# A change to a kernel

A Trainium2 kernel in Tile. Each change is traced through the code before it is run; then its result is given, and at the end why.

## The inputs

From the reference program:

~~~python
D_MODEL = 1024
BATCH = 1
SEQ = 512
DEPTH = 1
PLE_DIM = 256
CONV_WIDTH = 1024
CONV_K = 3
N_HEADS = 4
QK_DIM = 1024
V_DIM = 2048
DK = QK_DIM // N_HEADS
DV = V_DIM // N_HEADS
CHUNK = 64
EPS = 1e-6
SPLIT_SIZES = (CONV_WIDTH, CONV_WIDTH, CONV_WIDTH, CONV_WIDTH,
               QK_DIM, QK_DIM, V_DIM, V_DIM, V_DIM, N_HEADS, N_HEADS,
               D_MODEL, D_MODEL)
N_IN = sum(SPLIT_SIZES)
SPLIT_POINTS = tuple(int(s) for s in np.cumsum(SPLIT_SIZES)[:-1])
kernel_name = "hybrid_shortconv_mlstm_gated_merge"
_drawn_inputs = setup_inputs
def setup_inputs(seed: int = 0) -> dict:
    key = jax.random.key(seed)
    ks = jax.random.split(key, 16)
    nrm = jax.random.normal
    f32 = jnp.float32
    x = nrm(ks[0], (BATCH, SEQ, D_MODEL), f32)
    p = nrm(ks[1], (DEPTH, BATCH, SEQ, PLE_DIM), f32)
    g_mix = 1.0 + 0.02 * nrm(ks[2], (DEPTH, D_MODEL), f32)
    w_in = nrm(ks[3], (DEPTH, D_MODEL, N_IN), f32) * D_MODEL ** -0.5
    conv_w = nrm(ks[4], (DEPTH, CONV_K, CONV_WIDTH), f32) * CONV_K ** -0.5
    conv_b = 0.02 * nrm(ks[5], (DEPTH, CONV_WIDTH), f32)
    w_a_out = nrm(ks[6], (DEPTH, CONV_WIDTH, D_MODEL), f32) * CONV_WIDTH ** -0.5
    gb_noise = 0.1 * nrm(ks[7], (DEPTH, 2 * N_HEADS), f32)
    f_offset = jnp.concatenate([jnp.zeros((N_HEADS,), f32), jnp.linspace(3.0, 6.0, N_HEADS, dtype=f32)])
    b_gates = gb_noise + f_offset
    g_head = 1.0 + 0.02 * nrm(ks[8], (DEPTH, V_DIM), f32)
    w_b_out = nrm(ks[9], (DEPTH, V_DIM, D_MODEL), f32) * V_DIM ** -0.5
    w_o = nrm(ks[10], (DEPTH, D_MODEL, D_MODEL), f32) * D_MODEL ** -0.5
    g_ple = 1.0 + 0.02 * nrm(ks[11], (DEPTH, D_MODEL), f32)
    w_ple_gate = nrm(ks[12], (DEPTH, D_MODEL, D_MODEL), f32) * D_MODEL ** -0.5
    w_ple = nrm(ks[13], (DEPTH, PLE_DIM, D_MODEL), f32) * PLE_DIM ** -0.5
    g_final = 1.0 + 0.02 * nrm(ks[14], (D_MODEL,), f32)
    return {"x": x, "p": p, "g_mix": g_mix, "w_in": w_in, "conv_w": conv_w,
            "conv_b": conv_b, "w_a_out": w_a_out, "b_gates": b_gates,
            "g_head": g_head, "w_b_out": w_b_out, "w_o": w_o, "g_ple": g_ple,
            "w_ple_gate": w_ple_gate, "w_ple": w_ple, "g_final": g_final}
def setup_inputs(seed=0):
    import zlib
    import numpy as np
    out = dict(_drawn_inputs(seed))
    spreads = {}
    factors = {'g_mix': 4.185,
     'conv_b': 44.696,
     'g_head': 64.0,
     'g_ple': 64.0,
     'g_final': 8.251,
     'p': 8.0,
     'w_ple_gate': 8.0,
     'w_ple': 8.0}
    for name, (base, spread) in spreads.items():
        noise = np.random.default_rng([zlib.crc32(name.encode()), seed]).standard_normal(out[name].shape)
        drawn = base * np.exp(spread * noise) if base else spread * noise
        out[name] = __import__('jax').numpy.asarray(drawn.astype(out[name].dtype))
    for name, factor in factors.items():
        out[name] = (out[name] * factor).astype(out[name].dtype)
    return out
~~~

## The kernel

This version passes the check below. Parts that the changes do not touch are left out, as marked.

~~~python
from collections import deque
from contextlib import ExitStack
import concourse.bass as bass
import concourse.tile as tile
from concourse import mybir
from concourse.masks import make_identity
from concourse._compat import with_exitstack
F32 = mybir.dt.float32
F32R = mybir.dt.float32r
AF = mybir.ActivationFunctionType
ALU = mybir.AluOpType
P = 128
S = 512
NT = S // P
D = 1024
KT = D // P
PLE = 256
NH = 4
DK = 256
DV = 512
EPS = 1e-6
NEG = -1e30
XA, BA, CA, ZA = 0, 1024, 2048, 3072
Q, K, V, O, ZB = 4096, 5120, 6144, 8192, 10240
IG, GA, GB = 12288, 12296, 13320
HC = 4
HH = HC // 2
CW = 512
NRAW = 4
@with_exitstack
def hybrid_block(ctx, tc, x, p, g_mix, w_in, conv_w, conv_b, w_a_out, b_gates, g_head,
# ... lines 32 to 34 left out
    ET = mybir.EngineType
    ctx.enter_context(tc.manual_schedule(engines={ET.PE, ET.Activation, ET.DVE, ET.Pool}))
    const = ctx.enter_context(tc.tile_pool(name="const", bufs=1))
    wraw = ctx.enter_context(tc.tile_pool(name="wraw", bufs=NRAW))
    wsplit = ctx.enter_context(tc.tile_pool(name="wsplit", bufs=2))
    ps_mm = ctx.enter_context(tc.tile_pool(name="ps_mm", bufs=4, space=bass.MemoryType.PSUM))
    ps_x = ctx.enter_context(tc.tile_pool(name="ps_x", bufs=4, space=bass.MemoryType.PSUM))
    dram = ctx.enter_context(tc.tile_pool(name="dram", bufs=1, space=bass.MemoryType.DRAM))
    def open_pool(name, bufs=1, **kw):
        c = tc.tile_pool(name=name, bufs=bufs, reuse_waits="tile", **kw)
        return c, c.__enter__()
    def close(*cs):
        for c in cs:
            c.__exit__(None, None, None)
# ... lines 49 to 55 left out
    H2 = S // 2
    def chunk(view, k0, pieces):
        got, pos = [], 0
        for c, n in pieces:
            got.append((view[:, k0:k0 + HC, c:c + n], slice(0, HC), slice(pos, pos + n)))
            pos += n
        chunks.append(got)
        return len(chunks) - 1
    def block(view, pieces, halves=(0, HC)):
        for k0 in halves:
            operands.append((chunk(view, k0, pieces), []))
    def pair(view, p1, p2, on_dve=0):
        where = ((p1, 0), (p1, HC), (p2, HC), (p2, 0)) if on_dve == 2 else ((p1, 0), (p1, HC), (p2, 0), (p2, HC))
        b11, b21, b12, b22 = (chunk(view, k, p) for p, k in where)
        if on_dve == 2:
            b12, b22 = b22, b12
        e2, e3 = (dve if on_dve >= n else None for n in (2, 1))
        t3 = [(b12, b22, e3)]
        operands.extend([(b11, [(b11, b12, None)]), (b21, [] if e3 else t3), (b11, [(b11, b22, e2)]),
                         (b22, t3 if e3 else []), (b11, [(b11, b21, e2)]), (b12, []), (b11, [])])
# ... lines 76 to 108 left out
    for i, (r, add) in enumerate(operands):
        last_use[r] = i
        for to, c, eng in add:
# ... lines 112 to 115 left out
    raws, splits, pieces, active, fresh = {}, {}, deque(), [], []
    def load_raw(between=None):
        i = state["raw"]
        state["raw"] += 1
        raws[i] = spare[i] if i in spare else wraw.tile([P, HC, CW], F32, name=f"wraw{i}", tag="wraw")
        for src, ks, cs in chunks[i]:
            nc.sync.dma_start(raws[i][:, ks, cs], src)
            if between:
                between = between()
        if i in begun:
            active.append(begin_sum(i))
    def add_chunk(to, c, ks):
        for src, _, cs in chunks[c]:
            nc.gpsimd.dma_start(raws[to][:, ks, cs], src[:, ks, :], accum_op=ALU.add)
    def begin_sum(i):
        yield
        yield
        for h in range(2):
            add_chunk(i, begun[i], slice(HH * h, HH * h + HH))
    def load_free():
        while state["raw"] < len(chunks):
            i = state["raw"]
            if (spare[i] is None) if i in spare else (sum(c not in spare for c in raws) >= NRAW):
                break
            load_raw()
    def split_tiles(i, h):
        parts = [wsplit.tile([P, HH, CW], F32R, name=f"w{u}{i}{h}", tag=f"w{u}{h}", align_bytes=256)
                 for u in ("hi", "lo")]
        splits.setdefault(i, []).append(parts)
        return raws[operands[i][0]][:, HH * h:HH * h + HH, :], *parts
    def split_half(i, h, e_lo=None):
        t, hi, lo = split_tiles(i, h)
        act.activation(hi, t, AF.Copy)
        (e_lo or dve).tensor_tensor(lo, t, hi.bitcast(F32), ALU.subtract)
        ks = slice(HH * h, HH * h + HH)
        for to, c, eng in operands[i][1]:
            if eng is not None:
                eng.tensor_tensor(raws[to][:, ks, :], raws[to][:, ks, :], raws[c][:, ks, :], ALU.add)
            else:
                add_chunk(to, c, ks)
        if h == 1:
            done(i)
    def done(i):
        for c in [c for c in raws if last_use[c] == i]:
            del raws[c]
        load_free()
    def queue_split():
        i = state["split"]
        if i < len(operands):
            state["split"] = i + 1
            pieces.extend((i, h) for h in range(2))
    def next_operand(follow=True):
        i = state["use"]
        state["use"] += 1
        while pieces:
            split_half(*pieces.popleft())
        if follow:
            queue_split()
        got = splits.pop(i)
        return [[got[kt // HH][u][:, kt % HH, :] for kt in range(HC)] for u in range(2)]
    def tick():
        new = [g for g in fresh if not next(g, True)]
        fresh.clear()
        if pieces:
            split_half(*pieces.popleft())
        active[:] = [g for g in active if not next(g, True)] + new
    def step(*some):
        tick()
        fresh.extend(g for g in some if g is not None)
    def drain():
        while active or fresh:
            tick()
    def mm3(ps, a, b, first, last, **kw):
        pe.matmul(ps, lhsT=a[0], rhs=b[0], start=first, stop=False, **kw)
        pe.matmul(ps, lhsT=a[0], rhs=b[1], start=False, stop=False, **kw)
        pe.matmul(ps, lhsT=a[1], rhs=b[0], start=False, stop=last, **kw)
    def cut(hi, lo, src, scale=None):
        if scale is None:
            act.activation(hi, src, AF.Copy)
            dve.tensor_tensor(lo, src, hi.bitcast(F32), ALU.subtract)
        else:
            act.activation(hi, src, AF.Copy, scale=scale)
            dve.scalar_tensor_tensor(lo, src, scale, hi.bitcast(F32), ALU.mult, ALU.subtract)
    def newton(e, a, r):
        dve.tensor_tensor(e, a, r, ALU.mult)
        dve.tensor_tensor(e, e, r, ALU.mult)
        dve.tensor_scalar(e, e, -0.5, 1.5, ALU.mult, ALU.add)
    ident = const.tile([P, P], F32, name="ident")
    make_identity(nc, ident)
    cmask = const.tile([P, P], F32, name="cmask")
# ... lines 206 to 208 left out
    mhalf = const.tile([P, NT], F32, name="mhalf")
    pool.memset(mhalf, -0.5)
    ones = const.tile([P, 1], F32, name="ones")
    dve.memset(ones, 1.0)
    nmr = const.tile([64, S], F32R, name="nmr", align_bytes=256)
    pool.memset(nmr.bitcast(F32), 0.0)
    sel = const.tile([64, NH, P], F32R, name="sel", align_bytes=256)
    pool.memset(sel.bitcast(F32), 0.0)
    ple_d = dram.tile([P, NT, D], F32, name="ple_d")
    yt_d = [dram.tile([P, 2, HC, H2], F32, name=f"yt_d{h}") for h in range(NH)]
    qk_d = {h: dram.tile([P, 4, S], F32, name=f"qk_d{h}") for h in (1, 3)}
    sg_d = [dram.tile([P, NT, CW], F32, name=f"sg_d{g}") for g in range(4)]
    z_d = {h: dram.tile([P, NT, DV], F32, name=f"z_d{h}") for h in (1, 3)}
    hn_ctx, hnp = open_pool("hn", side="right")
    hn_hi = hnp.tile([P, KT, S], F32R, name="hn_hi", align_bytes=256)
    hn_lo = hnp.tile([P, KT, S], F32R, name="hn_lo", align_bytes=256)
    hn = (hn_hi, hn_lo)
    hs_ctx, hsp = open_pool("hs", side="right")
    hs = {i: [hsp.tile([P, HC, H2], F32R, name=f"hs{i}{u}", align_bytes=256) for u in range(2)] for i in (1, 0, 3, 2)}
    tp_ctx, tp = open_pool("temps")
    def temp(tag, name=None, dt=F32):
        return tp.tile([P, S], dt, name=name or tag, tag=tag, bufs={"c": 3}.get(tag, 2))
    order = ["ma", "mb"]
    def bank(m, tag=None):
        return ps_mm.tile([P, S], F32, name="mm", tag=tag or order[m // 2], bufs=2)
    def block_fm(post=None):
        pss = [None] * 4
        for c in range(2):
            w = next_operand()
            for m in range(4):
                if c == 0:
                    pss[m] = bank(m)
                for kt in range(HC):
                    mm3(pss[m], [u[kt][:, m * P:(m + 1) * P] for u in w], [u[:, c * HC + kt, :] for u in hn],
                        c == 0 and kt == 0, c == 1 and kt == HC - 1)
                step(post(m, pss[m]) if c == 1 else None)
    def block_tm(lhs, post):
        pss = [None] * NT
        for c, (parts, k0) in enumerate(lhs):
            w = next_operand()
            for t in range(NT):
                if c == 0:
                    pss[t] = bank(t)
                for kt in range(HC):
                    mm3(pss[t], [u[:, k0 + kt, t * P:(t + 1) * P] for u in parts], [u[kt] for u in w],
                        c == 0 and kt == 0, c == len(lhs) - 1 and kt == HC - 1)
                step(post(t, pss[t]) if c == len(lhs) - 1 else None)
    def strassen(lhs, sink, fm=False, groups=1, place=None, at_once=False):
        acc, bb, cc, sn, sv = ([None, None] for _ in range(5))
        def product(j, banks, tag, task):
            for g in range(groups):
                w = next_operand()
                x = lhs[j * groups + g]
                for i in range(2):
# ... lines 263 to 273 left out
                    step(task(i) if g == groups - 1 else None)
        def snap(to, i, tag, src, scale):
            to[i] = temp(tag)
            act.activation(to[i], src, AF.Copy, scale=scale)
        def out(u, v, op, n, t):
            c = place(n, t) if place else temp("c")
            dve.tensor_tensor(c, u, v, op)
            return c
        def t1(i):
            snap(sn, i, "s", acc[i], 1.0)
            yield
        def t2(i):
            c = out(sn[i], bb[i], ALU.add, 0, i)
            yield
            yield from sink(0, i, c)
        def t3(i):
            snap(sv, i, "v", cc[i], 1.0)
            yield
        def t5(i):
            snap(sn, i, "s", acc[i], -1.0)
            c = out(sn[i], cc[i], ALU.subtract, 1, i)
            yield
            yield from sink(1, i, c)
        def t6(i):
            snap(sn, i, "s", acc[i], -1.0)
            c = out(sn[i], sv[i], ALU.subtract, 1, 2 + i)
            if not at_once:
                yield
            yield from sink(1, 2 + i, c)
# ... lines 303 to 311 left out
    def sink_conv(c, u, v, ya, ct):
# ... lines 313 to 316 left out
        def taps(f):
            to = v[:, part[f]]
            dve.tensor_scalar(to, u[:, f, 2:], w[f][2], None, ALU.mult)
            for j in range(2):
                dve.scalar_tensor_tensor(to, u[:, f, j:j + H2], w[f][j], to, ALU.mult, ALU.add)
        def put(src, h):
            if not ya:
                ya.extend(hp.tile([P, KT, S], F32R, name=f"ya{i}", tag=t, align_bytes=256) for i, t in enumerate(("qk", "vv")))
            to = [t[:, c:c + 2, h * H2:(h + 1) * H2] for t in ya]
            src = src.rearrange("p (f s) -> p f s", f=2)
            act.activation(to[0], src, AF.Copy)
            yield
            dve.tensor_tensor(to[1], src, to[0].bitcast(F32), ALU.subtract)
        def split(t):
            return t.rearrange("p (f s) -> p f s", f=2)
        def first(i, src):
            if i == 0:
                held["x"] = src
                return
            dve.memset(u[:, :, :2], 0.0)
            dve.tensor_tensor(u[:, :, 2:], split(held["x"]), split(src), ALU.mult)
            for f in range(2):
                yield
                taps(f)
        def second(i, src):
            if i == 0:
                for f in range(2):
                    dve.scalar_tensor_tensor(v[:, part[f]], v[:, part[f]], b[f], src[:, part[f]], ALU.add, ALU.mult)
                return
            z = temp("e", "cz")
            act.activation(z, src, AF.Sigmoid)
            dve.tensor_tensor(v, v, src, ALU.mult)
            yield
            dve.tensor_tensor(v, v, z, ALU.mult)
            yield
            yield from put(v, 0)
        def third(i, src):
            if i == 0:
                held["b"] = src
                return
            z = temp("e", "cz")
            act.activation(z, src, AF.Sigmoid)
            g = held["g"] = ct[0]
            dve.tensor_tensor(g, held["b"], src, ALU.mult)
            yield
            dve.tensor_tensor(g, g, z, ALU.mult)
        def fourth(i, src):
            if i == 0:
                held["x"] = ct[1]
                act.activation(held["x"], src, AF.Copy)
                yield
                return
            dve.tensor_copy(u[:, :, :2], u[:, :, H2:])
            dve.tensor_tensor(u[:, :, 2:], split(held["x"]), split(src), ALU.mult)
            g = held["g"]
# ... lines 372 to 377 left out
            yield
            yield from put(g, 1)
        def sink(n, t, src):
            yield from ((first, fourth), (second, third))[n][t // 2](t % 2, src)
        return sink
    start_ctx, sp = open_pool("start")
    pin = sp.tile([P, NT, PLE], F32, name="pin", tag="hsf0", align_bytes=256)
# ... lines 385 to 388 left out
    raws[0] = wraw.tile([P, HC, CW], F32, name="wraw0", tag="wraw")
    def load_ple(n):
        for src, ks, cs in chunks[0][2 * n:2 * n + 2]:
            nc.sync.dma_start(raws[0][:, ks, cs], src)
# ... lines 393 to 395 left out
    def keep_warm(n):
        for _ in range(n):
            pe.matmul(warm, lhsT=hn_lo[:, 0, :P], rhs=hn_lo[:, 0, :], start=True, stop=True)
    keep_warm(6)
    pT = [sp.tile([P, 2, S], F32R, name=f"pT{i}", tag="pT" if i else "hsf1", align_bytes=256) for i in range(2)]
    wg = sp.tile([P, KT, P], F32R, name="wg", align_bytes=256)
    prow = sp.tile([64, P], F32, name="prow")
    wg_raw = sp.tile([P, KT, 2 * NH], F32, name="wg_raw")
    bg = sp.tile([NH, 2], F32, name="bg")
    ss = sp.tile([P, NT], F32, name="ss")
    tmp = [sp.tile([P, NT], F32, name=f"rtmp{i}") for i in range(3)]
    ples = [temp(u, f"ple{i}") for i, u in enumerate("cccessvv")]
    xin = sp.tile([P, NT, D], F32, name="xin", tag="xin")
    hnf = sp.tile([P, KT, S], F32, name="hnf")
    sq = hnf[:, 0:2, :].rearrange("p k s -> p (k s)")
    x_v = x[0].rearrange("(t p) d -> p t d", p=P)
    for i in range(2):
# ... lines 413 to 416 left out
    load_raw()
    nc.gpsimd.dma_start(prow[0:8, :], g_mix[0].rearrange("(c p) -> c p", p=P))
    nc.gpsimd.dma_start(prow[8:32, :], conv_w[0].rearrange("j (c p) -> (j c) p", p=P))
    nc.gpsimd.dma_start(prow[32:40, :], conv_b[0].rearrange("(c p) -> c p", p=P))
    nc.gpsimd.dma_start(prow[40:56, :], g_head[0].rearrange("(c p) -> c p", p=P))
    nc.gpsimd.dma_start(prow[56:64, :], g_ple[0].rearrange("(c p) -> c p", p=P))
    nc.gpsimd.dma_start(wg_raw, w_in_v[:, :, IG:IG + 2 * NH])
    nc.gpsimd.dma_start(bg, b_gates[0].rearrange("(g h) -> h g", g=2))
    prm = const.tile([P, 64], F32, name="prm")
    gm = prm[:, 0:8]
# ... lines 427 to 431 left out
    def turn_p(k):
        pt = bank(k)
        for t in range(NT):
            pe.transpose(pt[:, t * P:(t + 1) * P], pin[:, t, k * P:(k + 1) * P], ident)
        return pt
    def square_x(t):
        act.activation(sq, xin[:, t, :], AF.Square, accum_out=ss[:, t:t + 1])
    def power_x(t):
        dve.tensor_scalar(tmp[0][:, t:t + 1], ss[:, t:t + 1], 1.0 / D, EPS, ALU.mult, ALU.add)
        pool.tensor_tensor(tmp[1][:, t:t + 1], tmp[0][:, t:t + 1], mhalf[:, :1], ALU.pow)
    def scale_x(t):
        a, r, e = (u[:, t:t + 1] for u in tmp)
        dve.scalar_tensor_tensor(e, r, a, r, ALU.mult, ALU.mult)
        dve.tensor_scalar(e, e, -0.5, 1.5, ALU.mult, ALU.add)
        dve.tensor_scalar(xin[:, t, :], xin[:, t, :], r, e, ALU.mult, ALU.mult)
    def turn_x(k):
        pt = ps_x.tile([P, S], F32, name="pt", tag="x")
        for t in range(NT):
            pe.transpose(pt[:, t * P:(t + 1) * P], xin[:, t, k * P:(k + 1) * P], ident)
        cut(hn_hi[:, k, :], hn_lo[:, k, :], pt, gm[:, k:k + 1])
    def join_x(k):
        dve.tensor_tensor(hnf[:, k:k + 2, :], hn_hi[:, k:k + 2, :].bitcast(F32), hn_lo[:, k:k + 2, :].bitcast(F32), ALU.add)
    def keep_ple(t, n, ps, on_dve=False):
        u = ples[4 * n + t]
        if on_dve:
            dve.tensor_copy(u, ps)
        else:
            act.activation(u, ps, AF.Copy)
    for h in range(2):
        split_tiles(0, h)
    def split_quarter(q, e_lo):
        hi, lo = (u[:, q % HH, :] for u in splits[0][q // HH])
        raw = raws[0][:, q, :]
        act.activation(hi, raw, AF.Copy)
        e_lo.tensor_tensor(lo, raw, hi.bitcast(F32), ALU.subtract)
    def quarter(q):
        hi, lo = (u[:, q % HH, :] for u in splits[0][q // HH])
        return hi, lo, raws[0][:, q, :]
    def low(hi, lo, src):
        dve.tensor_tensor(lo, src, hi.bitcast(F32), ALU.subtract)
    ptp = turn_p(0)
    dve.tensor_copy(pT[0][:, 0, :], ptp)
    hi, lo, raw = quarter(0)
    act.activation(hi, raw, AF.Copy)
    low(pT[0][:, 0, :], pT[1][:, 0, :], ptp)
    low(hi, lo, raw)
# ... lines 478 to 489 left out
    def ple_part(ps, n, k, t):
        mm3(ps, [u[:, k, t * P:(t + 1) * P] for u in pT], [whi[2 * n + k], wlo[2 * n + k]], k == 0, k == 1)
    pss = [ps_x.tile([P, S], F32, name="mmp", tag="x") for t in range(NT)]
    for i, (a, b) in enumerate(((pT[0], whi), (pT[1], whi), (pT[0], wlo))):
        for t in range(NT):
            pe.matmul(pss[t], lhsT=a[:, 0, t * P:(t + 1) * P], rhs=b[0], start=i == 0, stop=False)
    for t in range(NT):
        ple_part(pss[t], 0, 1, t)
    power_x(0)
    keep_ple(0, 0, pss[0], True)
    power_x(1)
    for hi, lo, raw in quarters:
        act.activation(hi, raw, AF.Copy)
        low(hi, lo, raw)
    keep_ple(1, 0, pss[1])
# ... lines 505 to 516 left out
    pt = ps_x.tile([P, S], F32, name="pt", tag="x")
# ... lines 518 to 530 left out
        src = wg_raw[:, :, g * NH:(g + 1) * NH]
# ... lines 532 to 536 left out
    for n in range(2):
        for t in range(NT):
            nc.sync.dma_start(ple_d[:, t, n * CW:(n + 1) * CW], ples[4 * n + t])
    load_free()
    pss = [bank(m) for m in range(4)]
# ... lines 542 to 544 left out
    for h in range(2):
        for m in range(4):
            for kt in range(HH):
                mm3(pss[m], [u[:, kt, m * P:(m + 1) * P] for u in w[h]], [u[:, h * HH + kt, :] for u in hn],
                    h == 0 and kt == 0, False)
            if h == 0:
                turn_x(HC + m)
# ... lines 552 to 555 left out
    def left():
        a11, a12 = (hnf[:, c * HC:(c + 1) * HC, :H2] for c in range(2))
        a21, a22 = (hnf[:, c * HC:(c + 1) * HC, H2:] for c in range(2))
        hsf = [sp.tile([P, HC, H2], F32, name=f"hsf{i}", tag=f"hsf{i}", align_bytes=256) for i in range(2)]
        yield
# ... lines 561 to 566 left out
        low = None
        for i, src, scale in ((0, hsf[0], 1.0), (3, a12, 1.0), (1, hsf[1], -1.0), (2, a21, 1.0)):
            act.activation(hs[i][0], src, AF.Copy, scale=scale)
            if low:
                dve.scalar_tensor_tensor(*low)
            low = (hs[i][1], src, scale, hs[i][0].bitcast(F32), ALU.mult, ALU.subtract)
            yield
        dve.scalar_tensor_tensor(*low)
    hq = [[u[:, c * HC:(c + 1) * HC, v * H2:(v + 1) * H2] for u in hn] for c, v in ((0, 0), (1, 0), (1, 1))]
    hn_lhs = [hq[0], hq[1], hs[0], hs[3], hs[1], hs[2], hq[2]]
    def keep_qk(m, ps, wait=None):
        u = temp("eevv"[m], "qk_s")
        act.activation(u, ps, AF.Copy)
        if wait is None:
            nc.gpsimd.dma_start(qk_d[1][:, m, :], u)
        else:
            wait.append(u)
        yield
    rows = sp.tile([NH, 8, S], F32, name="rows", tag="xin")
    li, lf, la, u1, off, bcf, ul0f, mxf = (rows[:, i, :] for i in range(8))
    bc, ul0, mx, lfv = (u.rearrange("h (t l) -> h t l", l=P) for u in (bcf, ul0f, mxf, lf))
    PAIR = {(j, t): t * (t + 1) // 2 + j for t in range(NT) for j in range(t + 1)}
    ul = rows[:, 2:5, :].rearrange("h a b -> h (a b)").rearrange("h (n s) -> h n s", s=P)
    mrow = lf
    carry = const.tile([NH, NT], F32, name="carry")
    def gate_rows():
# ... lines 593 to 598 left out
        act.activation(la, lf, AF.Abs)
        act.activation(la, la, AF.Exp, scale=-1.0)
        yield
        dve.tensor_scalar(u1, la, 1.0, None, ALU.add)
# ... lines 603 to 612 left out
        yield
        act.activation(ul[:, 0, :], ul0[:, 0, :], AF.Copy)
        for t in range(1, NT):
            n0, n1 = PAIR[(0, t - 1)], PAIR[(0, t)]
            act.activation(ul[:, n1:n1 + t, :], ul[:, n0:n0 + t, :], AF.Identity, bias=bc[:, t - 1, P - 1:P])
            act.activation(ul[:, n1 + t, :], ul0[:, t, :], AF.Copy)
        for t in range(NT):
            if t == 0:
# ... lines 621 to 625 left out
            if t % 2:
                yield
        act.activation(nmr[0:NH], mxf, AF.Copy, scale=-1.0)
        dve.scalar_tensor_tensor(mrow, mxf, -1.0, bcf, ALU.mult, ALU.subtract)
        yield
        ptc = ps_x.tile([P, S], F32, name="ptc", tag="x")
# ... lines 632 to 636 left out
        yield
        act.activation(colsb, ptc[:, :56], AF.Copy)
    colsb = const.tile([P, 56], F32, name="colsb")
    enm = const.tile([P, NT, NH], F32, name="enm")
    cols = const.tile([P, 8, NT], F32, name="cols")
    w = next_operand()
    psg = ps_x.tile([P, S], F32, name="psg", tag="x")
    for k in range(KT):
        pe.matmul(psg, lhsT=wg[:, k, :], rhs=hn_hi[:, k, :], start=k == 0, stop=False)
        pe.matmul(psg, lhsT=wg[:, k, :], rhs=hn_lo[:, k, :], start=False, stop=k == KT - 1)
    active.append(gate_rows())
    active.append(left())
    for m in range(4):
        for kt in range(HC):
            mm3(pss[m], [u[kt][:, m * P:(m + 1) * P] for u in w], [u[:, HC + kt, :] for u in hn],
                False, kt == HC - 1)
        step(keep_qk(m, pss[m]))
    def sink_gate(g):
        def sink(n, t, src):
            sg = temp("e", "sg") if n == 0 and t > 1 else src
            act.activation(sg, src, AF.Sigmoid)
            nc.scalar.dma_start(sg_d[g + n][:, t, :], sg)
            yield
        return sink
    qk_0 = []
    block_fm(lambda m, ps: keep_qk(m, ps, qk_0))
    drain()
    close(start_ctx)
    POFF = [0, 512, 896, 1152]
    T0 = [0, 128, 256, 384]
    def ptile(u, j, t):
        a = POFF[j] + (t - j) * P
        return u[:, a:a + P]
    def turn(h, y):
        yc = hp.tile([P, 2, 2, HC, H2], F32, name="yc", tag="vv", align_bytes=256)[:, 0]
        pts = {}
        for i in range(3):
            for v in range(2 * i - 2, 2 * i) if i else ():
                act.activation(yc[:, :, v, :], pts[v].rearrange("p (h s) -> p h s", h=2), AF.Copy,
                               scale=gh[:, 4 * h + v:4 * h + v + 1])
            for v in range(2 * i, 2 * i + 2) if i < 2 else ():
                pts[v] = ps_x.tile([P, S], F32, name="pty", tag="x")
                for t in range(NT):
                    pe.transpose(pts[v][:, t * P:(t + 1) * P], y[:, t, v * P:(v + 1) * P], ident)
            if i < 2:
                yield
        nc.gpsimd.dma_start(yt_d[h], yc)
    def qk_tile():
        both = hp.tile([P, 2, 4, S], F32R, name="qk", tag="qk", align_bytes=256)
        return [both[:, i] for i in range(2)]
    def recut(h, qk):
        for _ in range(7):
            yield
        raw = hp.tile([P, 2, 4, S], F32, name="qk_raw", tag="vv", align_bytes=256)[:, 0]
# ... lines 691 to 700 left out
    def scores(h, qk, pr, pp, done):
# ... lines 702 to 709 left out
        pnb = ps_x.tile([P, S], F32, name="pnb", tag="x")
        pe.matmul(pnb, lhsT=sel[:, h, :], rhs=nmr, start=True, stop=True)
        yield
        negb = hq2.tile([P, S], F32, name="negb")
        act.activation(negb, pnb, AF.Copy)
        negd = hq2.tile([P, NT, P], F32, name="negd")
        dve.tensor_tensor(negd, negb.rearrange("p (t l) -> p t l", l=P),
# ... lines 717 to 720 left out
        for k in range(NT + 3):
            if k < NT:
                t0 = min(T0[k], 256)
                sc[k] = ps_x.tile([P, S], F32, name="sc", tag="x")
                for d in range(2):
                    mm3(sc[k][:, t0:S], [u[:, 2 + d, k * P:(k + 1) * P] for u in qk],
                        [u[:, d, t0:S] for u in qk], d == 0, d == 1)
                e[k] = temp("e")
                for t in range(k, NT):
                    c = 4 * PAIR[(k, t)] + h
                    src = negd[:, t, :] if t == k else negb[:, t * P:(t + 1) * P]
                    act.activation(e[k][:, t * P:(t + 1) * P], src, AF.Exp, bias=colsb[:, c:c + 1])
            sl = {j: slice(POFF[j], POFF[j] + S - T0[j]) for j in range(k - 3, k) if 0 <= j < NT}
            if k - 2 in sl:
                act.activation(pr[0][:, sl[k - 2]], pp[:, sl[k - 2]], AF.Copy)
            if k - 3 in sl:
                dve.tensor_tensor(pr[1][:, sl[k - 3]], pp[:, sl[k - 3]], pr[0][:, sl[k - 3]].bitcast(F32), ALU.subtract)
            if k - 1 in sl:
                j = k - 1
                dve.scalar_tensor_tensor(pp[:, sl[j]], sc[j][:, T0[j]:], DK ** -0.5, e[j][:, T0[j]:], ALU.mult, ALU.mult)
            if k - 3 in sl and k - 3 > 0:
                pool.tensor_tensor(pp[:, T0[k - 3]:S], pp[:, T0[k - 3]:S], pp[:, sl[k - 3]], ALU.add)
            yield
            if k == NT:
                done()
    def head(h, qk):
        vv = []
        def sink_qk(n, t, src):
            fs, ps = slice(2 * (t % 2), 2 * (t % 2) + 2), slice(t // 2 * H2, (t // 2 + 1) * H2)
            src = src.rearrange("p (f s) -> p f s", f=2)
            if n == 1:
                nc.gpsimd.dma_start(qk_d[h + 1][:, fs, ps], src)
                return
            if not qk:
                qk.extend(qk_tile())
            cut(*[u[:, fs, ps] for u in qk], src)
            yield
        if h == 2:
            strassen(hn_lhs, sink_qk, True)
        pr = [hq2.tile([P, 1280], F32R, name=f"pr{i}", align_bytes=256) for i in range(2)]
        pp = hq2.tile([P, 1280], F32, name="pp")
        gt = []
        def sink_vo(n, t, src):
            if n == 0:
                if not vv:
                    both = hp.tile([P, 2, NT, DV], F32R, name="vv", tag="vv", align_bytes=256)
                    vv.extend(both[:, i] for i in range(2))
                act.activation(vv[0][:, t, :], src, AF.Copy)
                if t < 2:
                    yield
                dve.tensor_tensor(vv[1][:, t, :], src, vv[0][:, t, :].bitcast(F32), ALU.subtract)
            elif h % 2:
                so = temp("e", "so")
                act.activation(so, src, AF.Sigmoid)
                dve.tensor_tensor(gt[0][:, t, :], gt[0][:, t, :], so, ALU.mult)
# ... lines 776 to 778 left out
        def scored():
            both = hp.tile([P, 2, NT, DV], F32, name="gty", tag="qk", align_bytes=256)
            gt.extend(both[:, i] for i in range(2))
            if h % 2:
                nc.gpsimd.dma_start(gt[0], z_d[h])
        active.append(scores(h, qk, pr, pp, scored))
        strassen(hn_lhs, sink_vo)
        gt, y = gt
        den, dabs, inv, hss, hr, *htmp = (cols[:, i, :] for i in range(8))
        def denominators(psd):
            dve.tensor_copy(den, psd[:, :NT])
            dve.scalar_tensor_tensor(dabs, den, -1.0, den, ALU.mult, ALU.max)
            dve.tensor_tensor(dabs, dabs, enm[:, :, h], ALU.max)
            dve.reciprocal(inv, dabs)
            yield
        def weighted_sum(t, ps):
            dve.tensor_scalar(y[:, t, :], ps, inv[:, t:t + 1], None, ALU.mult)
            junk = temp("e", "junk")
            act.activation(junk, y[:, t, :], AF.Square, accum_out=hss[:, t:t + 1])
            yield
        late = []
        for t in range(NT):
            ps = ps_x.tile([P, S], F32, name="pv", tag="x")
            for j in range(t + 1):
                mm3(ps, [ptile(u, j, t) for u in pr], [u[:, j, :] for u in vv], j == 0, j == t)
            if t == 1:
                psd = ps_x.tile([P, S], F32, name="psd", tag="x")
                for i in range(NT):
                    pe.matmul(psd[:, i:i + 1], lhsT=pp[:, i * P:(i + 1) * P], rhs=ones, start=True, stop=True)
            late.append(weighted_sum(t, ps))
            if t == 0:
                step()
# ... lines 811 to 813 left out
        def norm(t):
            dve.scalar_tensor_tensor(y[:, t, :], y[:, t, :], hr[:, t:t + 1], gt[:, t, :], ALU.mult, ALU.mult)
        def rsqrt():
            a, r, e = htmp
            dve.tensor_scalar(a, hss, 1.0 / DV, EPS, ALU.mult, ALU.add)
            pool.tensor_tensor(r, a, mhalf, ALU.pow)
            yield
            newton(e, a, r)
            dve.tensor_tensor(hr, r, e, ALU.mult)
            for t in range(NT) if h % 2 else ():
                norm(t)
                if t == 1:
                    yield
        def sink_z(n, t, src):
            sz = temp("e", "sz")
            act.activation(sz, src, AF.Sigmoid)
            if n == 1:
                dve.tensor_tensor(src, sz, src, ALU.mult)
                nc.gpsimd.dma_start(z_d[h + 1][:, t, :], src)
                yield
                return
            dve.tensor_tensor(sz, sz, src, ALU.mult)
            dve.tensor_tensor(gt[:, t, :], gt[:, t, :], sz, ALU.mult)
            yield
            norm(t)
            yield
        active.append(rsqrt())
        if h % 2 == 0:
            strassen(hn_lhs, sink_z)
        return y
    def finish(h, y, wait):
        for _ in range(wait):
            yield
        yield from turn(h, y)
    hp_ctx, hp = open_pool("heads")
    hq_ctx, hq2 = open_pool("scores")
    qks = [qk_tile()] + [[] for _ in range(3)]
    for h in range(NH):
        y = head(h, qks[h])
        active.append(finish(h, y, 2 + h % 2))
        if h % 2 == 0:
            active.append(recut(h + 1, qks[h + 1]))
            strassen(hn_lhs, sink_gate(h))
    close(hq_ctx)
    ya = []
    mp_ctx, mp = open_pool("merge")
    m = mp.tile([P, NT, D], F32, name="m", tag="m")
    cv_ctx, cvp = open_pool("conv")
    cu = cvp.tile([P, 2, H2 + 2], F32, name="cu")
    cv = cvp.tile([P, S], F32, name="cv")
    ct = [m[:, 2 + i, CW:] for i in range(2)]
    for c in range(0, KT, 2):
        strassen(hn_lhs, sink_conv(c, cu, cv, ya, ct), True)
    close(hs_ctx, hn_ctx)
    yf_ctx, yfp = open_pool("yf", side="right")
    wb_ctx, wbp = open_pool("wb", side="right")
    yf = {h: (wbp if h == 3 else yfp).tile([P, 2, HC, H2], F32, name=f"yf{h}", tag=f"yf{h}", align_bytes=256) for h in (0, 2, 1, 3)}
    for h in (0, 2, 1, 3):
        nc.gpsimd.dma_start(yf[h], yt_d[h])
    hsf = wbp.tile([P, 2, HC, H2], F32, name="yhs", tag="yhs", align_bytes=256)
    hsf = [hsf[:, g] for g in range(2)]
    units = {}
    def left_high(k):
        j, g = divmod(k, 2)
        a11, a21, a12, a22 = (yf[2 * g + r][:, v] for r, v in ((0, 0), (0, 1), (1, 0), (1, 1)))
        src = (a11, a12, hsf[g], a12, a11, a21, a22)[j]
        both = wbp.tile([P, 2, HC, H2], F32R, name=f"l{k}", tag=f"ring{k % 3}", align_bytes=256)
        units[k] = [both[:, u] for u in range(2)]
        scale = -1.0 if j == 4 else 1.0
        act.activation(units[k][0], src, AF.Copy, scale=scale)
        return lambda: dve.scalar_tensor_tensor(both[:, 1], src, scale, both[:, 0].bitcast(F32), ALU.mult, ALU.subtract)
    def left_first():
        for _ in range(5):
# ... lines 887 to 903 left out
    def left_heads():
        yield
        for k in range(3, 14):
# ... lines 907 to 909 left out
            low()
            made.append(k)
            if k == 5:
                spare[place_b12] = wbp.tile([P, HC, CW], F32, name="wraws", tag="yhs", align_bytes=256)
# ... lines 914 to 919 left out
    def load_gate(to):
        if todo:
            n, t = todo.popleft()
            nc.gpsimd.dma_start(to, sg_d[n][:, t, :])
            sgb.append(to)
    def gate_conv(n):
        sga = [temp(u, "sga") for u in "sscc"]
        for t in range(NT):
            nc.sync.dma_start(sga[t], sg_d[2 + n][:, t, :])
        def post(t, ps):
            dve.tensor_tensor(m[:, t, n * CW:(n + 1) * CW], sga[t], ps, ALU.mult)
            yield
        return post
    active.append(left_first())
    block_tm([(ya, 0), (ya, HC)], gate_conv(0))
    close(cv_ctx)
    sg_ctx, sgp = open_pool("gates")
    for i in range(4):
        load_gate(temp("e", "sgb") if i > 1 else sgp.tile([P, S], F32, name=f"sgx{i}"))
    block_tm([(ya, 0), (ya, HC)], gate_conv(1))
    la, lb = (hp.tile([P, 2, 2, HC, H2], F32R, name=f"l{u}", tag=t, align_bytes=256) for u, t in (("a", "qk"), ("b", "vv")))
    o_a11, o_s1, o_s2, o_a12 = ([u[:, i, v] for v in range(2)] for u in (la, lb) for i in range(2))
    o_a22 = []
    f21, f1 = (yf[0][:, v] for v in range(2))
    f22 = yf[1][:, 0]
    f11 = []
    def quarter_turned(h, n):
        pts = [ps_x.tile([P, S], F32, name="pth", tag="x") for _ in range(2)]
        for i in range(HC):
            for t in range(2):
                k = n * HC + i
                pe.transpose(pts[i // 2][:, (i % 2) * H2 + t * P:(i % 2) * H2 + (t + 1) * P],
                             m[:, 2 * h + t, k * P:(k + 1) * P], ident)
        return [(slice(2 * i, 2 * i + 2), pts[i].rearrange("p (f s) -> p f s", f=2)) for i in range(2)]
    def cut_quarter(to, q):
        for ks, pt in q:
            cut(*[u[:, ks, :] for u in to], pt)
    made = []
    def keep_quarter(to, q):
        for ks, pt in q:
            act.activation(to[:, ks, :], pt, AF.Copy)
    def lefts_1():
        assert len(made) == 14 or max(made) >= 11
        q = quarter_turned(0, 1)
        yield
        keep_quarter(f21, q)
        q = quarter_turned(0, 0)
        yield
        keep_quarter(f22, q)
        dve.tensor_tensor(f1, f22, f21, ALU.subtract)
        yield
        cut(*o_s1, f1)
    def lefts_2():
        q = quarter_turned(1, 1)
        yield
        cut_quarter(o_a11, q)
        for ks, pt in q:
            f11.append((ks, temp("c", "f11")))
            act.activation(f11[-1][1].rearrange("p (f s) -> p f s", f=2), pt, AF.Copy)
    def lefts_3():
        for ks, f in f11:
            dve.tensor_tensor(f1[:, ks, :], f1[:, ks, :], f.rearrange("p (f s) -> p f s", f=2), ALU.add)
        act.activation(o_s2[0], f1, AF.Copy, scale=-1.0)
        yield
        q = quarter_turned(1, 0)
        yield
        cut_quarter(o_a12, q)
        yield
        dve.scalar_tensor_tensor(o_s2[1], f1, -1.0, o_s2[0].bitcast(F32), ALU.mult, ALU.subtract)
        for ks, pt in q:
            dve.tensor_tensor(f1[:, ks, :], f1[:, ks, :], pt, ALU.subtract)
        yield
        act.activation(o_s4[0], f1, AF.Copy)
        yield
        dve.tensor_tensor(o_s4[1], f1, o_s4[0].bitcast(F32), ALU.subtract)
        for ks, f in f11:
            dve.tensor_tensor(f21[:, ks, :], f.rearrange("p (f s) -> p f s", f=2), f21[:, ks, :], ALU.subtract)
        act.activation(o_s3[0], f21, AF.Copy)
        yield
        dve.tensor_tensor(o_s3[1], f21, o_s3[0].bitcast(F32), ALU.subtract)
        u = yfp.tile([P, 2, HC, H2], F32R, name="lc", tag="yf2", align_bytes=256)
        o_a22.extend(u[:, v] for v in range(2))
        act.activation(o_a22[0], f22, AF.Copy)
        yield
        dve.tensor_tensor(o_a22[1], f22, o_a22[0].bitcast(F32), ALU.subtract)
    def sink_heads(n, t, src):
        sg = sgb.popleft()
        mc = m[:, t, n * CW:(n + 1) * CW]
        dve.tensor_tensor(sg, sg, src, ALU.mult)
        dve.tensor_tensor(mc, mc, sg, ALU.add)
        yield
        if n == 1 and t % 2:
            active.append((lefts_1, lefts_2)[t // 2]())
        yield
        load_gate(sg)
    active.append(left_heads())
    strassen(units, sink_heads, groups=2, at_once=True)
    close(wb_ctx, sg_ctx)
    ep_ctx, ep = open_pool("end")
    wo_ctx, wop = open_pool("wo", side="right")
    ls = wop.tile([P, 2, 2, HC, H2], F32R, name="ls", align_bytes=256)
    o_s4, o_s3 = ([ls[:, i, v] for v in range(2)] for i in range(2))
    xr = ep.tile([P, NT, D], F32, name="xr")
    xs = [xr[:, (t + 2) % NT, :] for t in range(NT)]
    gfin = ep.tile([P, D], F32, name="gfin")
    ess = ep.tile([P, NT, 2], F32, name="ess")
    etot = ep.tile([P, NT], F32, name="etot")
    er = ep.tile([P, NT], F32, name="er")
    etmp = [ep.tile([P, NT], F32, name=f"etmp{i}") for i in range(3)]
    half = [slice(0, CW), slice(CW, D)]
    ple = {}
    def load_x(h, n):
        for t in range(2 * h, 2 * h + 2):
            nc.gpsimd.dma_start(xs[t][:, half[n]], x[0, t * P:(t + 1) * P, half[n]])
    def load_ends():
        u = mp.tile([P, NT, D], F32, name="ple", tag="m")
        for t in (2, 3, 0, 1):
            nc.sync.dma_start(u[:, t, :], ple_d[:, t, :])
            ple[t] = u[:, t, :]
        nc.sync.dma_start(gfin, g_final.partition_broadcast(P))
    h2 = {}
    def turn_to(h, n):
        if h not in h2:
            u = hp.tile([P, 2, KT, H2], F32R, name="h2", tag=("vv", "qk")[h], align_bytes=256)
            h2[h] = [u[:, v] for v in range(2)]
        pts = [ps_x.tile([P, S], F32, name="ptk", tag="x") for _ in range(2)]
        at = [pts[i % 2][:, i // 2 * H2:(i // 2 + 1) * H2] for i in range(HC)]
        for i in range(HC):
            for t in range(2):
                k = n * HC + i
                pe.transpose(at[i][:, t * P:(t + 1) * P], xs[2 * h + t][:, k * P:(k + 1) * P], ident)
        yield
        for i in range(HC):
            k = n * HC + i
            cut(h2[h][0][:, k, :], h2[h][1][:, k, :], at[i], gp[:, k:k + 1])
    load_x(1, 1)
    load_x(0, 0)
    active.append(lefts_3())
    acc, bb, cc = ([None, None] for _ in range(3))
    def residual(row, n, op, src, first, last):
        def post(i):
            t = 2 * (2 - row) + i
            sl = xs[t][:, half[n]]
            if first:
                act.activation(sl, src[i], AF.Copy, scale=-1.0 if op == ALU.subtract else 1.0)
                yield
                nc.gpsimd.dma_start(sl, x[0, t * P:(t + 1) * P, half[n]], accum_op=ALU.add)
                return
            dve.tensor_tensor(sl, sl, src[i], op)
            if last:
                sq = temp("c", "esq")
                act.activation(sq, sl, AF.Square, accum_out=ess[:, t, n:n + 1])
            yield
            if last and i == 1:
                yield from turn_to(2 - row, n)
        return post
    for left, banks, tag, row, n, op, first, last in (
            (o_a11, acc, order[0], 1, 0, ALU.add, True, False),
            (o_s1, cc, order[1], 2, 1, ALU.subtract, True, False),
            (o_a12, bb, "x", 1, 0, ALU.add, False, True),
            (o_s2, acc, None, 1, 1, ALU.subtract, False, False),
            (o_s4, cc, None, 1, 1, ALU.subtract, False, True),
            (o_s3, acc, None, 2, 1, ALU.subtract, False, True),
            (o_a22, acc, None, 2, 0, ALU.add, False, True)):
        w = next_operand()
        post = residual(row, n, op, banks, first, last)
        for i in range(2):
            if tag:
                banks[i] = ps_x.tile([P, S], F32, name="mmb", tag="x") if tag == "x" else bank(i, tag)
            for kt in range(HC):
                mm3(banks[i], [u[:, kt, i * P:(i + 1) * P] for u in left], [u[kt] for u in w],
                    bool(tag) and kt == 0, kt == HC - 1, skip_group_check=not tag)
            step(post(i))
    load_ends()
    def norm_scale():
        yield
        a, r, e = etmp
        dve.tensor_tensor(etot, ess[:, :, 0], ess[:, :, 1], ALU.add)
        dve.tensor_scalar(a, etot, 1.0 / D, EPS, ALU.mult, ALU.add)
        pool.tensor_tensor(r, a, mhalf, ALU.pow)
        yield
        newton(e, a, r)
        dve.tensor_tensor(er, r, e, ALU.mult)
    active.append(norm_scale())
    fss = ep.tile([P, NT, 4], F32, name="fss")
    xg = ep.tile([P, NT, CW], F32, name="xg")
    def gated(ps, t, c):
        sl = xs[t][:, c]
        g = temp("e")[:, :c.stop - c.start]
        act.activation(g, ps, AF.Sigmoid, scale=er[:, t:t + 1])
        dve.tensor_tensor(g, g, ple[t][:, c], ALU.mult)
        dve.tensor_tensor(sl, sl, g, ALU.add)
    def squares(t, c, i):
        act.activation(temp("c")[:, :c.stop - c.start], xs[t][:, c], AF.Square, accum_out=fss[:, t, i:i + 1])
    def gate_embedding(t, ps):
        gated(ps, t, half[0])
        yield
        squares(t, half[0], 0)
        pool.tensor_tensor(xg[:, t, :], xs[t][:, half[0]], gfin[:, half[0]], ALU.mult)
    def lhs_x(t, k):
        return [u[:, k, t % 2 * P:(t % 2 + 1) * P] for u in h2[t // 2]]
    pss = [None] * NT
    w = {}
    for c, ts in ((0, (2, 3)), (1, (2, 3)), (1, (0, 1)), (0, (0, 1))):
        if c not in w:
            w[c] = next_operand(len(w) == 0)
        begin = pss[ts[0]] is None
        for t in ts:
            if begin:
                pss[t] = bank(t)
            for kt in range(HC):
                mm3(pss[t], lhs_x(t, c * HC + kt), [u[kt] for u in w[c]], begin and kt == 0, not begin and kt == HC - 1)
            if (c, t) == (1, 1):
                queue_split()
            step(None if begin else gate_embedding(t, pss[t]))
    base = ep.tile([P, NT], F32, name="base")
    wl = []
    def last_part(t, cs, a, b, ps):
        for c in cs:
            if c == len(wl):
                wl.append(next_operand())
            for kt in range(HC):
                mm3(ps[:, :b - a], lhs_x(t, c * HC + kt), [u[kt][:, a:b] for u in wl[c]], c == 0 and kt == 0, c == 1 and kt == HC - 1)
            tick()
    fs = ep.tile([P, NT], F32, name="fs")
    def power(t, i):
        a, r, _ = (u[:, t:t + 1] for u in etmp)
        dve.tensor_scalar(a, fss[:, t, i:i + 1], 1.0 / D, base[:, t:t + 1], ALU.mult, ALU.add)
        pool.tensor_tensor(r, a, mhalf[:, :1], ALU.pow)
    def final_scale(t):
        a, r, e = (u[:, t:t + 1] for u in etmp)
        dve.scalar_tensor_tensor(e, r, a, r, ALU.mult, ALU.mult)
        dve.tensor_scalar(e, e, -0.5, 1.5, ALU.mult, ALU.add)
        dve.tensor_tensor(fs[:, t:t + 1], r, e, ALU.mult)
    def final(t, n, on_act=False):
        y = temp("sv"[n], "y")
        f = fs[:, t:t + 1]
        if n:
            dve.scalar_tensor_tensor(y, xs[t][:, half[1]], f, gfin[:, half[1]], ALU.mult, ALU.mult)
        elif on_act:
            act.activation(y, xg[:, t, :], AF.Copy, scale=f)
        else:
            dve.tensor_scalar(y, xg[:, t, :], f, None, ALU.mult)
        (nc.scalar if on_act else nc.sync).dma_start(out[0, t * P:(t + 1) * P, half[n]], y)
    pss = [bank(t) for t in range(NT)]
    for t in range(2):
        last_part(t, [0], 0, CW, pss[t])
    drain()
    for t in range(3):
        last_part(t, [1] if t < 2 else [0, 1], 0, CW, pss[t])
    psl = ps_x.tile([P, S], F32, name="mml", tag="x")
    last_part(3, [0, 1], 0, CW // 2, pss[3])
    last_part(3, [0, 1], CW // 2, CW, psl)
    dve.tensor_scalar(base, fss[:, :, 0], 1.0 / D, EPS, ALU.mult, ALU.add)
    q = [slice(CW, CW + CW // 2), slice(CW + CW // 2, D)]
    gated(pss[0], 0, half[1])
    squares(0, half[1], 1)
    power(0, 1)
    gated(pss[1], 1, half[1])
    squares(1, half[1], 1)
    power(1, 1)
    final_scale(0)
# ... lines 1182 to 1184 left out
    for n in range(2):
        final(1, n)
    gated(pss[2], 2, half[1])
    squares(2, half[1], 1)
    power(2, 1)
    gated(pss[3][:, :CW // 2], 3, q[0])
    squares(3, q[0], 1)
    final_scale(2)
    final(2, 1)
    gated(psl[:, :CW // 2], 3, q[1])
    final(2, 0, True)
    squares(3, q[1], 2)
    dve.tensor_scalar(base[:, 3:4], fss[:, 3, 1:2], 1.0 / D, base[:, 3:4], ALU.mult, ALU.add)
    power(3, 2)
    final_scale(3)
    final(3, 0, True)
    final(3, 1)
    close(ep_ctx, mp_ctx, hp_ctx, tp_ctx, wo_ctx, yf_ctx)
_INS = ["x", "p", "g_mix", "w_in", "conv_w", "conv_b", "w_a_out", "b_gates", "g_head",
        "w_b_out", "w_o", "g_ple", "w_ple_gate", "w_ple", "g_final"]
def kernel(**inputs):
    import numpy as np
    import concourse.bacc as bacc
    from concourse.bass_utils import run_bass_kernel_spmd as run
    nc = bacc.Bacc("TRN2", target_bir_lowering=False, num_devices=1)
    arrays, args = {}, []
    for name in _INS:
        a = np.ascontiguousarray(inputs[name])
        arrays[f"in_{name}"] = a
        args.append(nc.dram_tensor(f"in_{name}", a.shape, mybir.dt.from_np(a.dtype), kind="ExternalInput").ap())
    args.append(nc.dram_tensor("out_0", (1, S, D), F32, kind="ExternalOutput").ap())
    with tile.TileContext(nc) as tc:
        hybrid_block(tc, *args)
    r = run(nc, [arrays], core_ids=[0])
    return r.results[0]["out_0"]
~~~

## The check

Each version is built for the chip and then run in the instruction-level simulator with its race detector on. The run must end, and the outputs must be finite and agree with the reference within bounds. A version can fail by a data race, a semaphore race, a deadlock, NaN or inf, wrong values, a read of memory that it has not written, or a refusal by the build. The simulator fills memory that was never written with NaN and refuses most reads of bytes that still belong to an earlier tile. Tile gives a tile its slot at its first write; tiles of one tag take their slots in the order in which the code first writes them, while other ready work may be reordered; a deadlock over slots is found when the kernel is built.

## Change 1, to the kernel above

~~~diff
--- before.py
+++ after.py
@@ -1017,7 +1017,7 @@
     close(wb_ctx, sg_ctx)
     ep_ctx, ep = open_pool("end")
     wo_ctx, wop = open_pool("wo", side="right")
-    ls = wop.tile([P, 2, 2, HC, H2], F32R, name="ls", align_bytes=256)
+    ls = wop.tile([P, 2, 2, HC, H2], F32R, name="ls", tag="ls", align_bytes=256)
     o_s4, o_s3 = ([ls[:, i, v] for v in range(2)] for i in range(2))
     xr = ep.tile([P, NT, D], F32, name="xr")
     xs = [xr[:, (t + 2) % NT, :] for t in range(NT)]
@@ -1028,11 +1028,13 @@
     etmp = [ep.tile([P, NT], F32, name=f"etmp{i}") for i in range(3)]
     half = [slice(0, CW), slice(CW, D)]
     ple = {}
-    def load_x(h, n):
-        for t in range(2 * h, 2 * h + 2):
-            nc.gpsimd.dma_start(xs[t][:, half[n]], x[0, t * P:(t + 1) * P, half[n]])
+    def load_x():
+        for n, h in ((0, 1), (1, 0), (1, 1), (0, 0)):
+            for t in range(2 * h, 2 * h + 2):
+                nc.gpsimd.dma_start(xs[t][:, half[n]], x[0, t * P:(t + 1) * P, half[n]])
+            yield
     def load_ends():
-        u = mp.tile([P, NT, D], F32, name="ple", tag="m")
+        u = wop.tile([P, NT, D], F32, name="ple", tag="ls", align_bytes=256)
         for t in (2, 3, 0, 1):
             nc.sync.dma_start(u[:, t, :], ple_d[:, t, :])
             ple[t] = u[:, t, :]
@@ -1052,37 +1054,33 @@
         for i in range(HC):
             k = n * HC + i
             cut(h2[h][0][:, k, :], h2[h][1][:, k, :], at[i], gp[:, k:k + 1])
-    load_x(1, 1)
-    load_x(0, 0)
+    ends = load_x()
+    next(ends)
+    active.append(ends)
     active.append(lefts_3())
     acc, bb, cc = ([None, None] for _ in range(3))
-    def residual(row, n, op, src, first, last):
+    def residual(row, n, op, src, last):
         def post(i):
             t = 2 * (2 - row) + i
             sl = xs[t][:, half[n]]
-            if first:
-                act.activation(sl, src[i], AF.Copy, scale=-1.0 if op == ALU.subtract else 1.0)
-                yield
-                nc.gpsimd.dma_start(sl, x[0, t * P:(t + 1) * P, half[n]], accum_op=ALU.add)
-                return
             dve.tensor_tensor(sl, sl, src[i], op)
+            yield
+            if last and i == 1:
+                yield from turn_to(2 - row, n)
             if last:
                 sq = temp("c", "esq")
                 act.activation(sq, sl, AF.Square, accum_out=ess[:, t, n:n + 1])
-            yield
-            if last and i == 1:
-                yield from turn_to(2 - row, n)
         return post
-    for left, banks, tag, row, n, op, first, last in (
-            (o_a11, acc, order[0], 1, 0, ALU.add, True, False),
-            (o_s1, cc, order[1], 2, 1, ALU.subtract, True, False),
-            (o_a12, bb, "x", 1, 0, ALU.add, False, True),
-            (o_s2, acc, None, 1, 1, ALU.subtract, False, False),
-            (o_s4, cc, None, 1, 1, ALU.subtract, False, True),
-            (o_s3, acc, None, 2, 1, ALU.subtract, False, True),
-            (o_a22, acc, None, 2, 0, ALU.add, False, True)):
+    for left, banks, tag, row, n, op, last in (
+            (o_a11, acc, order[0], 1, 0, ALU.add, False),
+            (o_s1, cc, order[1], 2, 1, ALU.subtract, False),
+            (o_a12, bb, "x", 1, 0, ALU.add, True),
+            (o_s2, acc, None, 1, 1, ALU.subtract, False),
+            (o_s4, cc, None, 1, 1, ALU.subtract, True),
+            (o_s3, acc, None, 2, 1, ALU.subtract, True),
+            (o_a22, acc, None, 2, 0, ALU.add, True)):
         w = next_operand()
-        post = residual(row, n, op, banks, first, last)
+        post = residual(row, n, op, banks, last)
         for i in range(2):
             if tag:
                 banks[i] = ps_x.tile([P, S], F32, name="mmb", tag="x") if tag == "x" else bank(i, tag)
@@ -1102,7 +1100,7 @@
         dve.tensor_tensor(er, r, e, ALU.mult)
     active.append(norm_scale())
     fss = ep.tile([P, NT, 4], F32, name="fss")
-    xg = ep.tile([P, NT, CW], F32, name="xg")
+    xg = mp.tile([P, NT, D], F32, name="xg", tag="m")[:, :, half[0]]
     def gated(ps, t, c):
         sl = xs[t][:, c]
         g = temp("e")[:, :c.stop - c.start]
~~~

### Trace

1. Hunks in diff order.
 - `ls` in pool `wop` gets the tag "ls" (one slot, 2·2·4·256·4 B = 16 KiB per partition).
 - `load_x(h, n)` becomes a generator that loads four half-row groups of `xs` by GpSimd DMA, with a yield after each group.
 - `load_ends` takes `ple` from `wop`, tag "ls", instead of `mp`, tag "m".
 - The two direct loads become `next(ends)` plus an entry in `active`, ahead of `lefts_3()`.
 - `residual` loses `first`: the PSUM copy and the accumulating DMA go. The Square into `ess[:, t, n:n + 1]` moves below the yield and below `turn_to`.
 - The loop table loses its `first` column.
 - `xg` moves from `ep` to `mp`, tag "m", as the first half of a [P, 4, 1024] tile.

2. Load order against use. `next(ends)` issues (n=0, h=1): `xs[2]`, `xs[3]`, columns 0 to 511. Each later tick issues one more group: (1,0), then (1,1), then (0,0).
 The first product is `o_a11`, row 1, so t = 2·(2−1)+i = 2, 3 with n=0. Its post runs one tick after its step, and its bytes were loaded before the loop.
 The product `o_s1`, row 2, n=1, touches `xs[0]` and `xs[1]`, columns 512 up. That load is issued in the first tick, and the first `o_s1` post runs in the fourth.
 `o_s2` needs group (1,1), issued in tick two. `o_a22` needs (0,0), issued in tick three. Each load is traced before its reader, and Tile adds the wait on the DMA's semaphore. No unloaded `xs` is read.

3. Arithmetic of the new first branch. Before, `sl` became ±PSUM and then had x added by DMA. Now `dve.tensor_tensor(sl, sl, src[i], op)` gives x ± PSUM directly, with the same sign in both cases. Only one tensor input is in PSUM, which the Trainium skill's PSUM page allows for VectorE. The removed accumulate took away a DMA that read and wrote `sl`; what follows it is now ordered by VectorE's write alone. The values agree.

4. PSUM accumulation. `acc` is read by the `o_a11` post one tick after its step, and `o_s2` adds to the same bank with start False much later. The engine reading it changes from ScalarE to VectorE, but the tick does not. Tile's tracking of the bank orders that read before the next matmul.

5. The "ls" slot. Is `ple` loaded over live `ls` bytes? `ls` is written in `lefts_3` through `o_s4` and `o_s3`, and last read by the matmuls of `o_s3`, the sixth product. `load_ends()` follows the loop, so the `ple` DMAs wait for those matmuls. The matmuls depend only on weights loaded earlier in the code. Both tiles are 16 KiB, and `wo_ctx` closes only after the last `gated`. No cycle, no overlap.

6. The "m" slot. The last reads of `m` are the transposes of `quarter_turned(1, 0)` in `lefts_3`. `xg` is first written in `gate_embedding`, well after them. `xg[:, t, :]` is 512 wide, matching `gfin[:, half[0]]`. This closes.

7. The moved Square. Who writes each column of `ess` before `norm_scale` reads it? The reader is `dve.tensor_tensor(etot, ess[:, :, 0], ess[:, :, 1], ALU.add)`, all four rows, both columns. The last writer is the post of `o_a22` with i=1: row 2 gives t = 1, n = 0, hence `ess[:, 1, 0:1]`.
 The ticks have to be counted. `tick` first advances `fresh`, then `active`, and then appends the survivors of `fresh` to `active`; a survivor is not advanced twice in one tick.
 Let tick A be the one in the step of `o_a22`, i=1.
 - Tick A: post(0) of `o_a22` does its subtract or add and yields. After the tick, post(1) goes into `fresh`.
 - Then `load_ends()` and `active.append(norm_scale())` run, without a tick. `next_operand` calls `split_half`, not `tick`.
 - Tick A+1 (gate loop, c=0, t=2): post(1) does `dve.tensor_tensor(sl, sl, src[i], op)` and stops at `yield`. From `active`, post(0) does its Square into `ess[:, 0, 0]`; post(1) of `o_s3` finishes its cuts and Square into `ess[:, 1, 1]`; `norm_scale` reaches its first `yield`.
 - Tick A+2 (c=0, t=3): `active` begins with `norm_scale`, then post(1). `norm_scale` executes the `etot` add. post(1) enters `turn_to(0, 0)`, issues its transposes and yields.
 - Tick A+3: post(1) does the cuts, leaves `turn_to`, and only now issues the Square with `accum_out=ess[:, 1, 0:1]`.

8. Does anything else write `ess[:, 1, 0]` before A+2? Column n=0 of rows 0 and 1 belongs only to `o_a22`, the sole row-2, n=0 product with `last` True. `ess` is a fresh tile of `ep` with no memset in the printed lines. So the add reads a 4-byte element per partition that the tile has not yet had written.
 Could the scheduler move the Square ahead? VectorE and ScalarE are under `manual_schedule`, and the add is traced first, so dependency tracking treats the Square as a write after a read and keeps it behind.
 For comparison, the old code put the Square in tick A+1, before the add. The old order was correct by exactly one tick; the move costs two.

9. Other rows. `ess[:, 2:4, 0]` comes from `o_a12`, and `ess[:, 2:4, 1]` from `o_s4`, all several ticks earlier. `h2[0]`, n=0, is cut in A+3, before its use in the last group (0, (0, 1)). Only the one element per partition is affected.

10. Weighing. The slots, loads, signs and PSUM order hold. The early read of `ess[:, 1, 0]` happens on every schedule, because it lies in the traced order itself. The bytes are either never written (NaN) or those of an earlier tile of that left-side region, which the simulator refuses. Either way the expected first failure is a read of memory that was not written under that tile; NaN in `etot`, and through `er` in the outputs, would be only its consequence.

Verdict before the run: it reads memory that it has not written, or goes out of bounds (chance of passing: 4 in 100).

### Result

The version read memory that it had not written, or went out of bounds.

~~~text
RuntimeError: Attempt to read data for sbuf tensor ess_7126 (id: 938) accessed memory that's potentially conflicting with
  - wraws_6678 (line 913, id: 870)
~~~

## Trying a fix

Steps 7 and 8 found it: the `etot` add reads `ess[:, 1, 0]` before the moved Square writes it. The refused tensor `ess_7126` is that tile; `wraws_6678`, from line 913, previously held its bytes. The Square must precede `yield`, since `gated` needs `er` too soon for `norm_scale` to wait.

~~~diff
--- before.py
+++ after.py
@@ -1065,10 +1065,10 @@
             sl = xs[t][:, half[n]]
             dve.tensor_tensor(sl, sl, src[i], op)
-            yield
-            if last and i == 1:
-                yield from turn_to(2 - row, n)
             if last:
                 sq = temp("c", "esq")
                 act.activation(sq, sl, AF.Square, accum_out=ess[:, t, n:n + 1])
+            yield
+            if last and i == 1:
+                yield from turn_to(2 - row, n)
         return post
     for left, banks, tag, row, n, op, last in (
~~~

The last Square now falls in the tick before the `etot` add, so all eight columns of `ess` are written first. The order of `esq` among the "c" tiles is again that of the passing kernel. The staged x loads, direct adds, `ple` in "ls" and `xg` in "m" stay. The remaining risk is a second fault in those new slots or loads that the early stop hid, but their sizes and traced order agree. Chance of passing: 90 in 100.

The patched version passed the check.

The run confirms the order (the patched version was not run on a chip). The patch cures the read; it gives up the deferral of the Square behind `turn_to`, for every last product. "The Square must precede `yield`" is too strong: it could follow `yield` but precede `turn_to`, with `norm_scale` queued through `fresh` behind post(1); `er` would still be written in A+3. That variant was not run.

## Why change 1 failed

The deciding rule is the checker's refusal of a read of bytes that still belong to an earlier tile; the order of read and write comes from the code. Before the change the Square stood ahead of the post's first `yield`, one tick before the `etot` add.

On a chip this would do harm (not run): Tile's tracking follows traced order, so the add takes stale bytes into `etot`, `er` and the gate of row tile t=1.

The trace in hindsight. Step 7 decided it, and step 8 rightly finds no other writer and an old margin of one tick; both hold on a recount.

Two side statements are false. Step 10 gives as its second case "those of an earlier tile of that left-side region": the earlier tile comes from `wbp`, opened with `side="right"`. Step 5 says "The matmuls depend only on weights loaded earlier": they also read `o_s3`, written in `lefts_3`, and accumulate into `acc`; no cycle follows.

The first result settles step 10's alternative: an earlier tile's bytes, not never-written memory. The patched version's pass agrees with steps 2 to 6 on the loads, signs and slots. No line is left out between the making of `ess` and the `etot` add, so steps 7 and 8 rest on printed code.

To carry over. When a write is moved past yields in a tick-driven generator, count the ticks of each write, above all of the one traced last, against every reader of its bytes, including their order inside one tick. Check every element of the reduced tile, not only the first rows.
